# A change to a kernel

A Trainium2 kernel in raw Bass. Each change is traced through the code before it is run; then its result is given, and at the end why.

## The inputs

From the reference program:

~~~python
D_MODEL = 1024
BATCH = 1
SEQ = 1024
DEPTH = 1
DEC_BATCH = 8
DEC_SEQ = 1
PAST_LEN = 8192
PAGE_SIZE = 128
H_RET = 8
DK_RET = 64
DV_RET = 64
RET_WIDTH = H_RET * DV_RET
RET_CHUNK = 128
RET_ROPE_BASE = 10000.0
H_ATT = 8
HD_ATT = 64
ATT_WIDTH = H_ATT * HD_ATT
ATT_ROPE_THETA = 500000.0
ROT_DIMS = HD_ATT // 4
DILATIONS = ((128, 1), (512, 4), (2048, 16))
WINDOW_MAX = 2048
Q_BLOCK = 128
MIX_WIDTH = RET_WIDTH + ATT_WIDTH
PROJ_WIDTH = 4 * RET_WIDTH + 3 * ATT_WIDTH
PROJ_SPLITS = (RET_WIDTH, 2 * RET_WIDTH, 3 * RET_WIDTH, 4 * RET_WIDTH,
               4 * RET_WIDTH + ATT_WIDTH, 4 * RET_WIDTH + 2 * ATT_WIDTH)
D_FF = 2816
CONV_W = 3
PLE_DIM = 256
LN_EPS = 1e-5
ALPHA = (2 * DEPTH) ** 0.25
BETA = (8 * DEPTH) ** -0.25
kernel_name = "hymba_retnet_dilated_convffn_step"
_drawn_inputs = setup_inputs
def setup_inputs(seed: int = 0) -> dict:
    key = jax.random.key(seed)
    ks = jax.random.split(key, 22)
    f32 = jnp.float32
    win_buf = min(WINDOW_MAX, PAST_LEN)
    two_f = 2 * D_FF
    def nrm(k, shape, scale):
        return jax.random.normal(k, shape, f32) * scale
    return {
        'x_prompt': nrm(ks[0], (BATCH, SEQ, D_MODEL), 1.0),
        'x_sample': nrm(ks[1], (DEC_BATCH, DEC_SEQ, D_MODEL), 1.0),
        'cache_k_win': nrm(ks[2], (DEPTH, DEC_BATCH, win_buf, H_ATT, HD_ATT), 1.0),
        'cache_v_win': nrm(ks[3], (DEPTH, DEC_BATCH, win_buf, H_ATT, HD_ATT), 1.0),
        'state_ret': nrm(ks[4], (DEPTH, DEC_BATCH, H_RET, DK_RET, DV_RET), 0.5),
        'state_conv': nrm(ks[5], (DEPTH, DEC_BATCH, CONV_W - 1, two_f), 1.0),
        'p_prompt': nrm(ks[6], (DEPTH, BATCH, SEQ, PLE_DIM), 1.0),
        'p_sample': nrm(ks[7], (DEPTH, DEC_BATCH, DEC_SEQ, PLE_DIM), 1.0),
        'ln_in_g': 1.0 + nrm(ks[8], (D_MODEL,), 0.02),
        'ln_in_b': nrm(ks[9], (D_MODEL,), 0.02),
        'w_in': nrm(ks[10], (DEPTH, D_MODEL, PROJ_WIDTH), D_MODEL ** -0.5),
        'w_out': nrm(ks[11], (DEPTH, MIX_WIDTH, D_MODEL), BETA * MIX_WIDTH ** -0.5),
        'ln1_g': 1.0 + nrm(ks[12], (DEPTH, D_MODEL), 0.02),
        'ln1_b': nrm(ks[13], (DEPTH, D_MODEL), 0.02),
        'w_up': nrm(ks[14], (DEPTH, D_MODEL, two_f), D_MODEL ** -0.5),
        'conv_w': nrm(ks[15], (DEPTH, CONV_W, two_f), CONV_W ** -0.5),
        'conv_b': nrm(ks[16], (DEPTH, two_f), 0.02),
        'w_down': nrm(ks[17], (DEPTH, D_FF, D_MODEL), BETA * D_FF ** -0.5),
        'w_ple_gate': nrm(ks[18], (DEPTH, D_MODEL, D_MODEL), D_MODEL ** -0.5),
        'w_ple_proj': nrm(ks[19], (DEPTH, PLE_DIM, D_MODEL), BETA * PLE_DIM ** -0.5),
        'ln2_g': 1.0 + nrm(ks[20], (DEPTH, D_MODEL), 0.02),
        'ln2_b': nrm(ks[21], (DEPTH, D_MODEL), 0.02),
    }
def setup_inputs(seed=0):
    import zlib
    import numpy as np
    out = dict(_drawn_inputs(seed))
    spreads = {}
    factors = {'ln1_g': 2.824, 'ln1_b': 2.692, 'conv_b': 6.469, 'ln2_g': 2.943, 'ln2_b': 2.748}
    for name, (base, spread) in spreads.items():
        noise = np.random.default_rng([zlib.crc32(name.encode()), seed]).standard_normal(out[name].shape)
        drawn = base * np.exp(spread * noise) if base else spread * noise
        out[name] = __import__('jax').numpy.asarray(drawn.astype(out[name].dtype))
    for name, factor in factors.items():
        out[name] = (out[name] * factor).astype(out[name].dtype)
    return out
~~~

## The kernel

This version passes the check below. Parts that the changes do not touch are left out, as marked.

~~~python
from contextlib import ExitStack
import numpy as np
import concourse.bass as bass
from concourse import mybir
F32 = mybir.dt.float32
F16 = mybir.dt.float16
ALU = mybir.AluOpType
ACT = mybir.ActivationFunctionType
AX_X = mybir.AxisListType.X
ds = bass.ds
P = 128
D = 1024
SEQ = 1024
NB = 8
NT = SEQ // P
KD = D // P
H = 8
E = 64
HP = H // 2
HW = H * E
# ... lines 21 to 32 left out
BASE = 4
PASSES = ((0, 0), (0, 1), (1, 0))
def build(nc, x_prompt, x_sample, cache_k, cache_v, state_ret, state_conv, p_prompt, p_sample,
          ln_in_g, ln_in_b, w_in, w_out, ln1_g, ln1_b, w_up, conv_w, conv_b, w_down,
          w_ple_gate, w_ple_proj, ln2_g, ln2_b,
          c_ident, c_rope_ret, c_rope_att, c_decay, c_gq, c_kdec, c_gchunk, c_mask, c_gsample, c_own, c_sum,
          y_prompt, y_sample, kwin_p, vwin_p, ret_p, conv_p, kwin_s, vwin_s, ret_s, conv_s, debug=None):
    outer = ExitStack()
    with outer:
# ... lines 42 to 44 left out
        own, before = [], []
# ... lines 46 to 81 left out
        scratch = nc.dram_tensor("scratch", (7, NB, HW), F32, kind="Internal").ap()
# ... lines 83 to 85 left out
        w_in_v = w_in.rearrange("a (k p) (j h n) -> p (a k) j h n", p=P, j=7, n=P)
        proj = outer.enter_context(ExitStack())
        STG = sb(proj, "STG", [P, 2, 2, 512])
# ... lines 89 to 92 left out
        GQ = sb(tables, "R_GQ", [P, HP, P])
        KDEC = sb(tables, "R_KDEC", [P, HW])
        GCH = sb(tables, "R_GCH", [P, HP])
        with ExitStack() as st:
# ... lines 97 to 103 left out
            (const_in, stats_done, aggr_done, var_ready, rstd_ready, xn_ready, gained,
             h_ready, h_copied, turned, hi_ready, lo_ready, w_free, whi, tab_in) = sems(
                "const_in stats_done aggr_done var_ready rstd_ready xn_ready gained "
                    "h_ready h_copied turned hi_ready lo_ready w_free whi tab_in")
# ... lines 108 to 112 left out
            w_in_s = sems("w_in_s0 w_in_s1")
            with nc.Block() as block:
                @block.sync
                def _(sp):
                    sp.sem_inc(w_free, 2)
# ... lines 118 to 121 left out
                    def load_w(c):
                        sp.wait_ge(w_free, BASE + c + 1)
                        for k in range(2):
                            sp.dma_start(STG[:, c % 2, k].rearrange("p (j n) -> p j n", j=4),
                                         w_in_v[:, 2 * c + k, 0:4, 0, :]).then_inc(w_in_s[c % 2], 16)
# ... lines 127 to 131 left out
                    load_w(0)
                    load_w(1)
# ... lines 134 to 138 left out
                    load_w(2)
                    load_w(3)
# ... lines 141 to 149 left out
                def _(dve):
# ... lines 151 to 172 left out
                    def split(c):
                        dve.wait_ge(whi, BASE + c + 1)
                        nc.vector.scalar_tensor_tensor(WS[:, 0, 1, 2 * c:2 * c + 2], STG[:, c % 2], S_W,
                                                       WS[:, 0, 0, 2 * c:2 * c + 2], ALU.mult, ALU.subtract).then_inc(w_free, 1)
# ... lines 177 to 248 left out
                def _(act):
# ... lines 250 to 256 left out
                    def split(c):
                        act.wait_ge(w_in_s[c % 2], BASE + 32 * (c // 2) + 32)
                        nc.scalar.activation(WS[:, 0, 0, 2 * c:2 * c + 2], STG[:, c % 2], ACT.Copy,
# ... lines 260 to 277 left out
        with ExitStack() as st:
            STATE = sb(st, "STATE", [P, HP, P])
# ... lines 280 to 298 left out
            (z_ready, z_turned, v_ready, halves, rotated, qkt_ready, qg_ready, kg_ready, scored, sd_ready,
             out_ready, stats, stats_seen, aggr, var_ready, rstd_ready, state_ready, normed, r_ready, r_turned, rhi,
             rlo, pe_go, zs_out, w_free, whi, state_zero) = sems(
                "z_ready z_turned v_ready halves rotated qkt_ready qg_ready kg_ready scored sd_ready "
                    "out_ready stats stats_seen aggr var_ready rstd_ready state_ready normed r_ready r_turned rhi "
                    "rlo pe_go zs_out w_free whi state_zero")
            w_in_s = sems("w_in_s0 w_in_s1")
            def steps(body):
                def run(eng):
                    with eng.Fori(0, HP - 1) as p:
                        body(eng, p, False)
                    body(eng, HP - 1, True)
                return run
            def staggered(body):
                def run(eng):
                    body(eng, 0, "first")
                    with eng.Fori(1, HP - 1) as p:
                        body(eng, p, "middle")
                    body(eng, HP - 1, "last")
                    body(eng, HP, "after")
# ... lines 319 to 327 left out
            with nc.Block() as block:
                @block.sync
                def _(sp):
                    sp.sem_inc(w_free, 2)
                    def body(sp, p, last):
                        for c in range(4):
                            sp.wait_ge(w_free, BASE + 4 * p + c + 1)
                            for k in range(2):
                                if last:
                                    sp.dma_start(STG[:, c % 2, k, 0:384].rearrange("p (j n) -> p j n", j=3),
                                                 w_in_v[:, 2 * c + k, 4:7, 0, :]).then_inc(w_in_s[c % 2], 16)
                                else:
                                    sp.dma_start(STG[:, c % 2, k].rearrange("p (j n) -> p j n", j=4),
                                                 w_in_v[:, 2 * c + k, 0:4, p + 1, :]).then_inc(w_in_s[c % 2], 16)
                        sp.wait_ge(rotated, BASE + 18 * p + 18)
                        sp.wait_ge(v_ready, BASE + 9 * p + 9)
                        sp.dma_start(scratch[0:4, :, ds(p * P, P)].rearrange("j b n -> b j n"),
                                     ZS[:NB].rearrange("b (j n) -> b j n", j=4)).then_inc(zs_out, 16)
                    steps(body)(sp)
                    sp.wait_ge(state_ready, BASE + HP * NT)
# ... lines 348 to 350 left out
                    sp.wait_ge(zs_out, BASE + 16 * HP + 32)
                    clear_before(sp)
                @block.tensor
                def _(pe):
                    def body(pe, p, kind):
                        slot = p % 2
                        for s in range(nsteps(kind)):
                            if kind != "after":
                                n = P if s < NT else NB
                                if s == 0:
                                    pe.wait_ge(w_free, BASE + 4 * p + 2)
# ... lines 362 to 374 left out
                            if t is not None:
                                pe.wait_ge(rotated, BASE + 18 * q + 2 * t + 2)
# ... lines 377 to 381 left out
                            if t is not None:
                                pe.wait_ge(qkt_ready, BASE + 8 * q + t + 1)
                                pe.wait_ge(sd_ready, BASE + 8 * q + t)
                                for h in range(2):
                                    r = slice(h * E, (h + 1) * E)
# ... lines 387 to 410 left out
                def _(act):
                    def body(act, p, kind):
                        cols = 384 if kind == "last" else 512
                        for s in range(nsteps(kind)):
# ... lines 415 to 437 left out
                            if s in (1, 3, 5, 7) and kind != "after":
                                c = s // 2
                                act.wait_ge(w_in_s[c % 2], BASE + 64 * p + 32 * (c // 2) + 32)
                                if c == 0:
                                    act.wait_ge(z_ready, BASE + 9 * p)
                                nc.scalar.activation(WS[:, (p + 1) % 2, 0, 2 * c:2 * c + 2, 0:cols], STG[:, c % 2, :, 0:cols],
# ... lines 444 to 446 left out
                def _(dve):
                    nc.vector.memset(STATE[:], 0.0).then_inc(state_zero, 1)
                    dve.wait_ge(state_zero, BASE + 1)
                    def turn_pairs(p, s, n, out):
                        dve.wait_ge(z_ready, BASE + 9 * p + s + 1)
                        dve.wait_ge(rotated, BASE + 18 * p + 2 * s)
# ... lines 453 to 459 left out
                        nc.vector.tensor_tensor(o[:, :, 0], c[:, :, 0], d[:, :, 1], ALU.subtract).then_inc(rotated, 1)
                        nc.vector.tensor_tensor(o[:, :, 1], c[:, :, 1], d[:, :, 0], ALU.add).then_inc(rotated, 1)
                    def body(dve, p, kind):
                        cols = 384 if kind == "last" else 512
                        for s in range(nsteps(kind)):
# ... lines 465 to 473 left out
                            if t is not None:
                                dve.wait_ge(out_ready, BASE + 8 * q + t - 3)
                                dve.wait_ge(qkt_ready, BASE + 8 * q + t + 1)
                                dve.wait_ge(rotated, BASE + 18 * q + 2 * t + 2)
# ... lines 478 to 487 left out
                            if t is not None:
                                dve.wait_ge(out_ready, BASE + 8 * q + t + 1)
                                for h in range(2):
                                    r = slice(h * E, (h + 1) * E)
# ... lines 492 to 507 left out
                                                               MT[:, 0, qu, u * P:(u + 1) * P], ALU.mult, ALU.subtract).then_inc(rlo, 1)
                            if s in (1, 3, 5, 7) and kind != "after":
                                c = s // 2
                                dve.wait_ge(whi, BASE + 4 * p + c + 1)
                                nc.vector.scalar_tensor_tensor(WS[:, (p + 1) % 2, 1, 2 * c:2 * c + 2, 0:cols], STG[:, c % 2, :, 0:cols],
                                                               S_W, WS[:, (p + 1) % 2, 0, 2 * c:2 * c + 2, 0:cols],
                                                               ALU.mult, ALU.subtract).then_inc(w_free, 1)
                            if t is not None:
                                dve.wait_ge(rstd_ready, BASE + 8 * q + t + 1)
                                for h in range(2):
                                    nc.vector.tensor_scalar(RN[:, h * E:(h + 1) * E], OB[:, h * E:(h + 1) * E], MV[:, h, 0:1],
                                                            RSTD[:, h:h + 1], ALU.subtract, ALU.mult).then_inc(normed, 1)
                                dve.wait_ge(normed, BASE + 16 * q + 2 * t + 2)
                                dve.wait_ge(r_turned, BASE + 8 * q + t - 1)
                                nc.vector.tensor_tensor(R[:, t % 2], RN[:], G[:, t], ALU.mult).then_inc(r_ready, 1)
                    staggered(body)(dve)
                @block.gpsimd
                def _(pool):
                    count_from_base(pool)
                    with pool.Fori(0, HP * NT) as n:
                        pool.wait_ge(var_ready, BASE + n + 1)
                        nc.gpsimd.tensor_tensor(RSTD[:], VE[:], EPSC[:], ALU.pow).then_inc(rstd_ready, 1)
        tables.close()
        end_stage()
        stage[0] = "attention"
        with ExitStack() as st:
            NG = HP * (NT + 1)
            NA = HP * NT
            LS, LP = 2, 5
            S_P = 1024.0
            ROPE = sb(st, "ROPE", [P, NT + 1, 2, E // 8])
            MASK = sb(st, "MASK", [P, SEQ])
            T1 = sb(st, "T1", [P, 64])
            T2 = sb(st, "T2", [P, 64])
            QKV = sb(st, "QKV", [P, 4, 384])
            QK16 = sb(st, "QK16", [P, 2, 2, 256], F16)
            QKT = sb(st, "QKT", [P, 2, NT, 4, P], F16)
            V16 = (WS[:, 0, :, :, 384:512], sb(st, "V16", [P, 2, NT, P], F16))
            PR = sb(st, "PR", [P, 3, SEQ])
            P16 = sb(st, "P16", [P, 4, 2 * SEQ], F16)
            PRT = sb(st, "PRT", [P, 4, 2 * NT, P], F16)
            MX = sb(st, "MX", [P, 4])
            NMX = sb(st, "NMX", [P, 4])
            SUM = sb(st, "SUM", [P, 4])
            RCP = sb(st, "RCP", [P, 4])
            Z, OB = PS[:, 0:2], PS[:, 6:8]
            def S(h):
                return PS[:, 2 + 2 * h:4 + 2 * h].rearrange("p b n -> p (b n)")
            def tile_of(g):
                p, q = divmod(g, NT + 1)
                return (NT * p + q, p, q) if 0 <= g < NG and q < NT else (None, None, None)
            def reach(g, lag):
                i, p, q = tile_of(g - LS - 1)
                if i is not None:
                    return 2 * i + 2 - lag
                return 2 * sum(tile_of(j)[0] is not None for j in range(g - LS))
            def stored(g):
                return sum(48 if i % (NT + 1) == NT else 32 for i in range(g % 4, g, 4))
            (tab_in, z_ready, copied, halves, rotated, qk_hi, qk_lo, v_hi, v_lo, scored, masked, neg_ready, exp_ready, rcp_ready,
             p_hi, p_lo, o_ready, mhi, mlo, w_free, whi, scaled) = sems(
                "tab_in z_ready copied halves rotated qk_hi qk_lo v_hi v_lo scored masked neg_ready exp_ready rcp_ready "
                    "p_hi p_lo o_ready mhi mlo w_free whi scaled")
            w_in_s = sems("w_in_s0 w_in_s1")
            out_st = sems("out_st0 out_st1 out_st2 out_st3")
            qk_turned = sems("qk_turned0 qk_turned1")
            p_turned = sems("p_turned0 p_turned1 p_turned2 p_turned3")
            def split_of(g):
                p, s = divmod(g, NT + 1)
                if g >= NG:
                    return [(4 * (HP - 1) + k, HP - 1, k) for k in (4 + 2 * (g - NG), 5 + 2 * (g - NG)) if k < KD]
                if p == HP - 1:
                    return [(4 * p + s - 4, p, s - 4)] if 4 <= s < NT else []
                return [(4 * p + s // 2, p, s // 2)] if s in (1, 3, 5, 7) else []
            def weights(p, c):
                if p == HP - 1:
                    return WS[:, c // 4, :, 2 * (c % 4):2 * (c % 4) + 2], STG[:, c % 2]
                return WS[:, (p + 1) % 2, :, 2 * c:2 * c + 2, 0:384], STG[:, c % 2, :, 0:384]
            with nc.Block() as block:
                @block.sync
                def _(sp):
# ... lines 588 to 601 stand in the diff
                            sp.wait_ge(qk_lo, BASE + i + 1)
                            sp.wait_ge(qk_turned[i % 2], BASE + 16 * (i // 2))
# ... lines 604 to 625 stand in the diff
                            sp.wait_ge(p_lo, BASE + x + 1)
                            if i >= 2:
                                sp.wait_ge(o_ready, BASE + i - 1)
# ... lines 629 to 643 stand in the diff
                    clear_before(sp)
                @block.gpsimd
                def _(pool):
                    count_from_base(pool)
                    for g in range(NG):
                        i, p, q = tile_of(g)
                        if i is None:
                            continue
                        pool.wait_ge(rotated, BASE + 2 * g + 2)
                        if i >= 2:
                            pool.wait_ge(qk_turned[i % 2], BASE + 16 * (i // 2))
                        nc.gpsimd.tensor_scalar(QK16[:, i % 2, 0], QKV[:, g % 4, 0:256], 1.0, None, ALU.mult).then_inc(qk_hi, 1)
                        pool.wait_ge(qk_hi, BASE + i + 1)
                        nc.gpsimd.tensor_tensor(QK16[:, i % 2, 1], QKV[:, g % 4, 0:256], QK16[:, i % 2, 0], ALU.subtract).then_inc(qk_lo, 1)
                        if p >= 2:
                            pool.wait_ge(o_ready, BASE + NT * (p - 1))
                        nc.gpsimd.tensor_scalar(V16[p % 2][:, 0, q], QKV[:, g % 4, 256:384], 1.0, None, ALU.mult).then_inc(v_hi, 1)
                        pool.wait_ge(v_hi, BASE + i + 1)
                        nc.gpsimd.tensor_tensor(V16[p % 2][:, 1, q], QKV[:, g % 4, 256:384], V16[p % 2][:, 0, q], ALU.subtract).then_inc(v_lo, 1)
                @block.tensor
                def _(pe):
                    def project(g):
                        p, s = divmod(g, NT + 1)
                        n = P if s < NT else NB
                        if s == 0:
                            pe.wait_ge(w_free, BASE + 4 * p + 2)
                        if g >= 2:
                            pe.wait_ge(copied, BASE + g - 1)
                        for k in range(KD):
                            for a, b in PASSES:
                                mm = nc.tensor.matmul(Z[:n, g % 2, 0:384], HT[:, a, k, s * P:s * P + n],
                                                      WS[:, p % 2, b, k, 0:384], start=(k == 0 and (a, b) == (0, 0)),
                                                      stop=(k == KD - 1 and (a, b) == (1, 0)))
                        mm.then_inc(z_ready, 1)
                    def score(g):
                        i, p, q = tile_of(g)
                        if i is None:
                            return
                        pe.wait_ge(qk_turned[i % 2], BASE + 16 * (i // 2 + 1))
                        if i >= 1:
                            pe.wait_ge(qk_turned[(i - 1) % 2], BASE + 16 * ((i - 1) // 2 + 1))
                        pe.wait_ge(masked, BASE + 2 * i)
                        for c in range(q // 4 + 1):
                            n = min(4, q + 1 - 4 * c)
                            for a, b in PASSES:
                                for h in range(2):
                                    r = slice(h * E, (h + 1) * E)
                                    mm = nc.tensor.matmul(PS[:, 2 + 2 * h + c, 0:n * P], QKT[r, p % 2, q, 2 * a],
                                                          QKT[r, p % 2, 4 * c:4 * c + n, 2 * b + 1],
                                                          start=(a, b) == (0, 0), stop=(a, b) == (1, 0))
                        mm.then_inc(scored, 1)
                    def values(g):
                        i, p, q = tile_of(g)
                        if i is None:
                            return
                        for h in range(2):
                            x = 2 * i + h
                            pe.wait_ge(p_turned[x % 4], BASE + 16 * (x // 4 + 1))
                        pe.wait_ge(v_lo, BASE + i + 1)
                        if q % 4 == 0 and i >= 8:
                            pe.wait_ge(mlo, BASE + i // 4 - 1)
                        for kb in range(q + 1):
                            for a, b in PASSES:
                                for h in range(2):
                                    mm = nc.tensor.matmul(OB[h * E:(h + 1) * E, q // 4, (q % 4) * P:(q % 4 + 1) * P],
                                                          V16[p % 2][:, b, kb, h * E:(h + 1) * E],
                                                          PRT[:, (2 * i + h) % 4, a * (q + 1) + kb],
                                                          start=(kb == 0 and (a, b) == (0, 0)), stop=(kb == q and (a, b) == (1, 0)))
                        mm.then_inc(o_ready, 1)
                    for g in range(NG + LP):
                        if g < NG:
                            project(g)
                        score(g - LS)
# ... lines 717 to 722 stand in the diff
                        nc.scalar.activation(PR[:, x % 3, 0:w], PR[:, x % 3, 0:w], ACT.Exp, scale=ATT_SCALE,
                                             bias=NMX[:, x % 4:x % 4 + 1], accum_out=SUM[:, x % 4:x % 4 + 1]).then_inc(exp_ready, 1)
                    def high(x):
                        w = (x // 2 % NT + 1) * P
                        act.wait_ge(rcp_ready, BASE + x + 1)
                        if x >= 4:
                            act.wait_ge(p_turned[x % 4], BASE + 16 * (x // 4))
                        nc.scalar.activation(P16[:, x % 4, 0:w], PR[:, x % 3, 0:w], ACT.Identity,
                                             scale=RCP[:, x % 4:x % 4 + 1]).then_inc(p_hi, 1)
                    def soften(g):
                        i, p, q = tile_of(g - LS - 1)
                        if i is None:
                            for x in range(max(0, reach(g - 1, 1)), reach(g, 1)):
                                high(x)
                            return
                        for x in (2 * i, 2 * i + 1):
                            exponential(x)
                            if x > reach(g - 1, 1):
                                high(x - 1)
                    def split(g):
                        for n, p, c in split_of(g):
                            if p < HP - 1:
                                act.wait_ge(w_in_s[c % 2], BASE + 64 * p + 32 * (c // 2) + 32)
                            else:
                                act.wait_ge(w_in_s[c % 2], BASE + 64 * p + 16 * (c // 2) + 16)
                            act.wait_ge(z_ready, BASE + (NT + 1) * (p if c < 4 else HP))
                            if p == HP - 1:
                                act.wait_ge(o_ready, BASE + NT * p)
                            dst, src = weights(p, c)
                            nc.scalar.activation(dst[:, 0], src, ACT.Copy, scale=S_W).then_inc(whi, 1)
                    def copy(g):
                        if g >= NG:
                            return
                        s = g % (NT + 1)
                        n = P if s < NT else NB
                        act.wait_ge(z_ready, BASE + g + 1)
                        if g >= 4:
                            act.wait_ge(out_st[g % 4], BASE + stored(g))
                            act.wait_ge(v_lo, BASE + g - 3 - (g - 4) // (NT + 1) - (1 if (g - 4) % (NT + 1) == NT else 0))
                        nc.scalar.activation(QKV[:n, g % 4], Z[:n, g % 2, 0:384], ACT.Copy, scale=UNSCALE).then_inc(copied, 1)
                    def out(g):
                        i, p, q = tile_of(g)
                        if i is not None and q % 4 == 3:
                            act.wait_ge(o_ready, BASE + i + 1)
                            nc.scalar.activation(MT[:, 0, HP + p, (q - 3) * P:(q + 1) * P], OB[:, q // 4], ACT.Copy,
                                                 scale=S_ACT / S_P).then_inc(mhi, 1)
                    for g in range(NG + LP + 2):
# ... lines 770 to 775 stand in the diff
                    dve.wait_ge(tab_in, BASE + 32)
                    def mask(x):
                        w = (x // 2 % NT + 1) * P
                        dve.wait_ge(scored, BASE + x // 2 + 1)
                        dve.wait_ge(p_lo, BASE + x - 2)
                        nc.vector.tensor_tensor_reduce(
                            out=PR[:, x % 3, 0:w], in0=S(x % 2)[:, 0:w], in1=MASK[:, SEQ - w:SEQ], scale=1.0, scalar=3 * NEG,
                            op0=ALU.add, op1=ALU.max, accum_out=MX[:, x % 4:x % 4 + 1]).then_inc(masked, 1)
                        dve.wait_ge(masked, BASE + x + 1)
                        nc.vector.tensor_scalar(NMX[:, x % 4:x % 4 + 1], MX[:, x % 4:x % 4 + 1], -ATT_SCALE, None,
                                                ALU.mult).then_inc(neg_ready, 1)
                    def invert(x):
                        b = x % 4
                        dve.wait_ge(exp_ready, BASE + x + 1)
                        nc.vector.tensor_scalar(SUM[:, b:b + 1], SUM[:, b:b + 1], 1.0 / S_P, None, ALU.mult).then_inc(scaled, 1)
                        dve.wait_ge(scaled, BASE + x + 1)
                        nc.vector.reciprocal(RCP[:, b:b + 1], SUM[:, b:b + 1]).then_inc(rcp_ready, 1)
                    def low(x):
                        w = (x // 2 % NT + 1) * P
                        dve.wait_ge(rcp_ready, BASE + x + 1)
                        dve.wait_ge(p_hi, BASE + x + 1)
                        nc.vector.scalar_tensor_tensor(P16[:, x % 4, w:2 * w], PR[:, x % 3, 0:w], RCP[:, x % 4:x % 4 + 1],
                                                       P16[:, x % 4, 0:w], ALU.mult, ALU.subtract).then_inc(p_lo, 1)
                    def soften(g):
                        i, p, q = tile_of(g - LS - 1)
                        if i is None:
                            for x in range(max(0, reach(g - 1, 1)), reach(g, 1)):
                                invert(x)
                            for x in range(max(0, reach(g - 1, 2)), reach(g, 2)):
                                low(x)
                            return
                        for x in (2 * i, 2 * i + 1):
                            mask(x)
                            if x > max(0, reach(g - 1, 1)):
                                invert(x - 1)
                            if x > 1 + max(0, reach(g - 1, 2)):
                                low(x - 2)
                    def split(g):
                        for n, p, c in split_of(g):
                            dve.wait_ge(whi, BASE + n + 1)
                            dst, src = weights(p, c)
                            nc.vector.scalar_tensor_tensor(dst[:, 1], src, S_W, dst[:, 0], ALU.mult, ALU.subtract).then_inc(w_free, 1)
                    def rotate(g):
                        if g >= NG:
                            return
                        s = g % (NT + 1)
                        n = P if s < NT else NB
                        dve.wait_ge(copied, BASE + g + 1)
                        dve.wait_ge(rotated, BASE + 2 * g)
                        o = QKV[:n, g % 4, 0:256].rearrange("p (g e) -> p g e", g=4)
                        z = o[:, :, 0:16].rearrange("p g (a e) -> p g a e", a=2)
                        c, d = (x[:n].rearrange("p (g a e) -> p g a e", a=2, e=8) for x in (T1, T2))
                        for j, dst in ((0, c), (1, d)):
                            nc.vector.tensor_tensor(dst, z, ROPE[:n, s, j].unsqueeze(1).unsqueeze(1).broadcast_to([n, 4, 2, 8]),
                                                    ALU.mult).then_inc(halves, 1)
                        dve.wait_ge(halves, BASE + 2 * g + 2)
                        nc.vector.tensor_tensor(o[:, :, 0:8], c[:, :, 0], d[:, :, 1], ALU.subtract).then_inc(rotated, 1)
                        nc.vector.tensor_tensor(o[:, :, 8:16], c[:, :, 1], d[:, :, 0], ALU.add).then_inc(rotated, 1)
                    def out(g):
                        i, p, q = tile_of(g)
                        if i is not None and q % 4 == 3:
                            dve.wait_ge(mhi, BASE + i // 4 + 1)
                            w = MT[:, :, HP + p, (q - 3) * P:(q + 1) * P]
                            nc.vector.scalar_tensor_tensor(w[:, 1], OB[:, q // 4], S_ACT / S_P, w[:, 0], ALU.mult,
                                                           ALU.subtract).then_inc(mlo, 1)
                    for g in range(NG + LP + 2):
                        soften(g)
                        split(g)
                        out(g - LP - 1)
                        rotate(g)
        proj.close()
        end_stage()
        stage[0] = "samples"
        R8 = NB * H
        PAT = 3
        LOG3 = float(np.log(3.0)) / ATT_SCALE
        with ExitStack() as st:
            ROW = sb(st, "ROW", [P, 7, E])
            GAM = sb(st, "GAM", [P, 1])
            OWN = sb(st, "OWN", [P, H])
# ... lines 856 to 884 left out
            def mix_parts(odd, j):
                r = slice(odd * E, (odd + 1) * E)
                src = MPS[r, j * R8:(j + 1) * R8].rearrange("p (b k t) -> p t k b", b=NB, t=2)[:, odd]
                return src, MTS[r, :, j * HP:(j + 1) * HP]
# ... lines 889 to 896 left out
            with nc.Block() as block:
                @block.sync
                def _(sp):
                    def load_k(b):
# ... lines 901 to 903 left out
                        sp.dma_start(QB[:, b], scratch[4, b:b + 1].broadcast_to([P, HW])).then_inc(k_in[b % 2], 16)
# ... lines 905 to 916 left out
                    for half in range(2):
                        r = slice(half * R8, (half + 1) * R8)
                        d = slice(half * E // 2, (half + 1) * E // 2)
                        sp.dma_start(GAM[r], c_gsample, allow_slow_non_contiguous=True).then_inc(ss_in, 16)
                        sp.dma_start(ROW[r], scratch.rearrange("j b (h e) -> (b h) j e", e=E)).then_inc(row_in, 16)
                        sp.dma_start(QKH[r], scratch[0:2].rearrange("j b (h e) -> (b h) j e", e=E)[:, :, d]).then_inc(ss_in, 16)
# ... lines 923 to 1056 left out
        with ExitStack() as st:
            WG = sb(st, "WG", [P, 2, KD + PLE // P, D], F16)
            STG = sb(st, "STG", [P, 2, D])
# ... lines 1060 to 1074 left out
            w_in_s = sems("w_in_s0 w_in_s1")
# ... lines 1076 to 1079 left out
            UP = STG[:].rearrange("p a (k n) -> p (a k) n", n=2 * P)
            with nc.Block() as block:
                @block.sync
                def _(sp):
                    for j, v in ((0, ln1_g), (1, ln1_b)):
                        sp.dma_start(LNP[:, j], v.broadcast_to([P, D])).then_inc(ln_in, 16)
                    for c, src in enumerate(chunks):
                        if c >= 2:
                            sp.wait_ge(wlo, BASE + c - 1)
                        sp.dma_start(STG[:, c % 2], src).then_inc(w_in_s[c % 2], 16)
# ... lines 1090 to 1162 left out
                def _(act):
                    def split(c, u, i):
                        act.wait_ge(w_in_s[u], BASE + 16 * i + 16)
                        nc.scalar.activation(WG[:, 0, c], STG[:, u], ACT.Copy, scale=S_W).then_inc(whi, 1)
# ... lines 1167 to 1215 left out
                def _(dve):
                    def split(c):
                        dve.wait_ge(whi, BASE + c + 1)
                        nc.vector.scalar_tensor_tensor(WG[:, 1, c], STG[:, c % 2], S_W, WG[:, 0, c], ALU.mult,
# ... lines 1220 to 1587 left out
def constants():
# ... lines 1589 to 1601 left out
    head = 2 * np.arange(HP)[None, :] + (np.arange(P) // E)[:, None]
# ... lines 1603 to 1613 left out
_INS = ['x_prompt', 'x_sample', 'cache_k_win', 'cache_v_win', 'state_ret', 'state_conv', 'p_prompt', 'p_sample',
        'ln_in_g', 'ln_in_b', 'w_in', 'w_out', 'ln1_g', 'ln1_b', 'w_up', 'conv_w', 'conv_b', 'w_down',
# ... lines 1616 to 1635 left out
~~~

## The check

Each version is built for the chip and then run in the instruction-level simulator with its race detector on. The run must end, and the outputs must be finite and agree with the reference within bounds. A version can fail by a data race, a semaphore race, a deadlock, NaN or inf, wrong values, a read of memory that it has not written, or a refusal by the build. The simulator fills memory that was never written with NaN and refuses most reads of bytes that still belong to an earlier tile. The race detector takes semaphore waits and drains, with what follows from them, as order. Queue order serves between TensorE's matmuls and transposes, except in the row-tile case below; on another engine it does not order a compute instruction's write after an earlier compute instruction's read, whatever the distance. It also counts as data races, when nothing orders them, two engines on one PSUM bank and 32-partition quadrant, reads included; two matmuls from different row tiles of one tiling mode into one bank and quadrant; and two Pool instructions in which different Q7 cores both read or both write the same 16 partitions, the cores being counted from each operand's start partition. A wait on an engine's compute instruction covers its earlier compute instructions. Most reads of SBUF or PSUM bytes last written under another tensor's name are refused, padding included.

## Change 1, to the kernel above

~~~diff
--- before.py
+++ after.py
@@ -588,14 +588,6 @@
                     sp.sem_inc(w_free, 2)
                     for dst, src in ((ROPE, c_rope_att), (MASK, c_mask)):
                         sp.dma_start(dst[:], src).then_inc(tab_in, 16)
-                    def load_w(p, c):
-                        sp.wait_ge(w_free, BASE + 4 * p + c + 1)
-                        if p == HP - 1:
-                            sp.dma_start(STG[:, c % 2], w_out[0, c * P:(c + 1) * P].rearrange("p (c n) -> p c n", c=2)).then_inc(w_in_s[c % 2], 16)
-                            return
-                        for k in range(2):
-                            sp.dma_start(STG[:, c % 2, k, 0:384].rearrange("p (j n) -> p j n", j=3),
-                                         w_in_v[:, 2 * c + k, 4:7, p + 1, :]).then_inc(w_in_s[c % 2], 16)
                     def turn_qk(g):
                         i, p, q = tile_of(g)
                         if i is not None:
@@ -604,22 +596,6 @@
                             if p >= 2:
                                 sp.wait_ge(scored, BASE + NT * (p - 1))
                             sp.dma_start_transpose(QKT[:, p % 2, q], QK16[:, i % 2].rearrange("p a n -> p (a n)")).then_inc(qk_turned[i % 2], 16)
-                    def store(g):
-                        if not 0 <= g < NG:
-                            return
-                        p, s = divmod(g, NT + 1)
-                        sp.wait_ge(rotated, BASE + 2 * g + 2)
-                        for j, pr, sm in ((1, kwin_p, kwin_s), (2, vwin_p, vwin_s)):
-                            cols = slice(j * P, (j + 1) * P)
-                            if s < NT:
-                                sp.dma_start(pr.rearrange("a b (t p) h e -> p (a b t) (h e)", p=P)[:, s, p * P:(p + 1) * P],
-                                             QKV[:, g % 4, cols]).then_inc(out_st[g % 4], 16)
-                            else:
-                                sp.dma_start(sm.rearrange("a b t h e -> (a b t) (h e)")[:, p * P:(p + 1) * P],
-                                             QKV[:NB, g % 4, cols]).then_inc(out_st[g % 4], 16)
-                        if s == NT:
-                            sp.dma_start(scratch[4:7, :, p * P:(p + 1) * P].rearrange("j b n -> b j n"),
-                                         QKV[:NB, g % 4].rearrange("b (j n) -> b j n", j=3)).then_inc(out_st[g % 4], 16)
                     def turn_p(g):
                         for x in range(max(0, reach(g - 1, 2)), reach(g, 2)):
                             i, q = x // 2, x // 2 % NT
@@ -629,15 +605,7 @@
                             sp.dma_start_transpose(PRT[:, x % 4, 0:2 * (q + 1)],
                                                    P16[:, x % 4, 0:2 * (q + 1) * P]).then_inc(p_turned[x % 4], 16)
                     for g in range(NG + LP + 2):
-                        p, s = divmod(g, NT + 1)
                         turn_qk(g - 1)
-                        store(g - 1)
-                        if g < NG:
-                            for c in ({0: (0, 1), 5: (2,), 6: (3,), 7: (4,), 8: (5,)} if p == HP - 1 else {0: (0, 1), 2: (2,), 4: (3,)}).get(s, ()):
-                                load_w(p, c)
-                        if g == NG + 1:
-                            load_w(HP - 1, 6)
-                            load_w(HP - 1, 7)
                         turn_p(g)
                     for u in range(4):
                         sp.wait_ge(out_st[u], BASE + stored(NG + u))
@@ -717,6 +685,38 @@
                         values(g - LP)
                 @block.scalar
                 def _(act):
+                    def load_w(p, c):
+                        act.wait_ge(w_free, BASE + 4 * p + c + 1)
+                        if p == HP - 1:
+                            act.dma_start(STG[:, c % 2], w_out[0, c * P:(c + 1) * P].rearrange("p (c n) -> p c n", c=2)).then_inc(w_in_s[c % 2], 16)
+                            return
+                        for k in range(2):
+                            act.dma_start(STG[:, c % 2, k, 0:384].rearrange("p (j n) -> p j n", j=3),
+                                         w_in_v[:, 2 * c + k, 4:7, p + 1, :]).then_inc(w_in_s[c % 2], 16)
+                    def store(g):
+                        if not 0 <= g < NG:
+                            return
+                        p, s = divmod(g, NT + 1)
+                        act.wait_ge(rotated, BASE + 2 * g + 2)
+                        for j, pr, sm in ((1, kwin_p, kwin_s), (2, vwin_p, vwin_s)):
+                            cols = slice(j * P, (j + 1) * P)
+                            if s < NT:
+                                act.dma_start(pr.rearrange("a b (t p) h e -> p (a b t) (h e)", p=P)[:, s, p * P:(p + 1) * P],
+                                             QKV[:, g % 4, cols]).then_inc(out_st[g % 4], 16)
+                            else:
+                                act.dma_start(sm.rearrange("a b t h e -> (a b t) (h e)")[:, p * P:(p + 1) * P],
+                                             QKV[:NB, g % 4, cols]).then_inc(out_st[g % 4], 16)
+                        if s == NT:
+                            act.dma_start(scratch[4:7, :, p * P:(p + 1) * P].rearrange("j b n -> b j n"),
+                                         QKV[:NB, g % 4].rearrange("b (j n) -> b j n", j=3)).then_inc(out_st[g % 4], 16)
+                    def loads(g):
+                        p, s = divmod(g, NT + 1)
+                        if g < NG:
+                            for c in ({0: (0, 1), 5: (2,), 6: (3,), 7: (4,), 8: (5,)} if p == HP - 1 else {0: (0, 1), 2: (2,), 4: (3,)}).get(s, ()):
+                                load_w(p, c)
+                        if g == NG:
+                            load_w(HP - 1, 6)
+                            load_w(HP - 1, 7)
                     def exponential(x):
                         w = (x // 2 % NT + 1) * P
                         act.wait_ge(neg_ready, BASE + x + 1)
@@ -770,6 +770,8 @@
                         soften(g)
                         split(g)
                         out(g - LP - 1)
+                        store(g - 1)
+                        loads(g)
                         copy(g)
                 @block.vector
                 def _(dve):
~~~

### Trace

1. Hunks in order.
 - Hunk 1 (sync): removes `load_w` from SP. It touches `STG` slots `c % 2`, `w_free` and `w_in_s[c % 2]`.
 - Hunk 2 (sync): removes `store` from SP. It touches `QKV[:, g % 4]`, `rotated`, `out_st[g % 4]`, the K/V window outputs and `scratch[4:7]`.
 - Hunk 3 (sync): removes the calls. SP keeps `turn_qk(g - 1)`, `turn_p(g)` and the final `out_st` waits. The loads of chunks 6 and 7 had stood at `g == NG + 1`.
 - Hunk 4 (scalar): adds `load_w` and `store` with `act.`, plus `loads(g)`, where chunks 6 and 7 now go at `g == NG`.
 - Hunk 5 (scalar): after `soften`, `split` and `out` it calls `store(g - 1)`, `loads(g)`, then `copy(g)`.

2. Legality. The DMAs are plain fp32 copies between DRAM and SBUF with no cast, and innermost runs are 128 or 512 elements. The Trainium skill's DMA page says ACT, like SP, issues HWDGE DMAs and that plain copies belong there. Both transposing calls, `sp.dma_start_transpose` for QKT and PRT, stay on SP. The same page warns about two transposing streams, and says a transpose beside ordinary DMAs needs nothing. No new tensor appears.

3. Is each load issued on ACT before the split that waits for it? Within one g, `split(g)` precedes `loads(g)`, so the load must belong to an earlier g.
 - p=0..2: loads c=0,1 at s=0, c=2 at s=2, c=3 at s=4. Splits run at s=1,3,5,7. Every load is earlier.
 - p=3: loads c=0,1 at s=0, 2 at s=5, 3 at s=6, 4 at s=7, 5 at s=8. Splits c=0..3 run at s=4..7, so c=2 splits at s=6 after its load at s=5, and c=3 at s=7 after s=6.
 - NG = 4*9 = 36. `split_of(36)` gives c=4,5, loaded at g=34 and 35. `split_of(37)` gives c=6,7, now loaded at g=36.
 Left at `NG + 1`, chunks 6 and 7 would have sat behind the split that needs them. The new `if g == NG:` avoids that.

4. Can `act.wait_ge(w_free, BASE + 4 * p + c + 1)` block ACT on work that needs later ACT work? `sp.sem_inc(w_free, 2)` makes the count above BASE 2 plus completed splits.
 - p=0, c=0,1 need 1 and 2: no split.
 - p=0, c=2 at g=2 needs 3: split 0, issued by DVE at g=1.
 - p=1, c=1 at g=9 needs 6: splits 0..3, the last at g=7.
 - p=3: c=2 at g=32 needs 15, so split 12 (g=31); c=3 at g=33 needs split 13 (g=32); c=4 at g=34 needs split 14; c=5 at g=35 needs split 15 (g=34).
 - c=6 and 7 at g=36 need 19 and 20, so splits 16 and 17, which DVE issues at g=36.
 The last pair is closest. ACT's `split(36)` has already issued both `whi` increments. DVE reaches its `split(36)` after `soften(36)` and `rotate(35)`. That rotate needs `copied` 36, from ACT's `copy(35)`. DVE's `soften(36)` needs `exp_ready` and `p_hi` from ACT's `soften(36)`, already passed. No later ACT instruction is needed.

5. Does DVE's `soften(g)` ever need ACT beyond its own `soften(g)`? For tile i, DVE runs mask(2i), invert(2i-1), low(2i-2), mask(2i+1), invert(2i), low(2i-1); for the first tile of a pair it runs only mask(2i), mask(2i+1), invert(2i). Where it runs, the last low needs `p_hi` for 2i-1. ACT runs exponential(2i), high(2i-1), exponential(2i+1), high(2i), without high(2i-1) for the first tile of a pair. All lie in the same g. On empty tiles both use the `reach` ranges with lag 1 for exp/high/invert, and lag 2 for low, so low trails high.

6. Can `act.wait_ge(rotated, BASE + 2 * g + 2)` in `store(g - 1)` deadlock? At ACT iteration g it needs DVE's rotate(g-1), which follows DVE soften(g-1), split(g-1) and out(g-7).
 - rotate(g-1) needs `copied` g, supplied by `copy(g-1)` in ACT's previous iteration.
 - split(g-1) needs `whi` and out(g-7) needs `mhi`, both from ACT iteration g-1.
 - mask in soften(g-1) handles tile position g-4, scored in PE iteration g-2. There `project(g-2)` waits `copied` g-3, from copy(g-4).
 - That score also needs `qk_turned` from SP iteration g-3, which needs Pool's `qk_lo`, hence rotate(g-4).
 Everything lies behind ACT. First trips: at g=0 store(-1) returns; at g=1 store(0) needs `rotated` 2, fed by copy(0).

7. Deep waits already on ACT, now with stores and loads behind them. At p=3, s=4 (g=31), `act.wait_ge(o_ready, BASE + NT * p)` needs 24. Tile 23 is at position 25, so values(25) runs in PE iteration 30. project(30) needs copy(28); score(28), tile 25, needs `masked` 50, from soften(30) for tile 24 at position 27. turn_p for x=46,47 happens at SP g=29, where `tile_of(26)` is empty and reach gives 2*24 = 48. Its `p_lo` 48 comes from DVE soften(29). ACT has passed soften(31) by then, so there is no cycle.

8. Does `copy(g)` still receive its stores? `act.wait_ge(out_st[g % 4], BASE + stored(g))` needs stores g-4, g-8, and so on. store(g-4) is issued in ACT iteration g-3. Example g=12: stored(12) sums i=0,4,8, where i=8 is the sample tile: 32+32+48 = 112. store(8) issues three DMAs of 16, so the count agrees.

9. Data order for the DMAs, since ACT queue order proves no completion. For `QKV`, K columns are covered by `rotated`. V columns were written by ACT's own `copy`, and DVE's rotation waited for `copied`, so the `rotated` wait carries that order. Overwriting slot g % 4 waits on `out_st` at full count. For `STG`, slot c % 2 is rewritten only after `w_free` for chunk c-2, incremented by the DVE split, which waited `whi` from ACT's read. Both readers are covered.

10. Semaphore counts. On `w_in_s[c % 2]`, p<3 adds 2*16 per chunk and two chunks per parity, so 64 per p; p=3 adds 16 each. For p=3, c=6 the wait is 192+48+16 = 256 beyond BASE, matching 192 plus four loads. The later load of a parity waits on `w_free` behind the split that consumed the former, so increments cannot mix. `out_st[g % 4]`: store(g) follows copy(g), which waited for store(g-4). `w_free` at BASE+1 and BASE+2 needs SP's 2 as well as the base; with BASE = 4 neither addition alone reaches 5, and the first DVE increment depends on these loads. The body of `count_from_base` is left out; PE already waits on `w_free` at BASE+2.

11. Did SP's transposes lean on the removed `rotated` or `w_free` waits? `turn_qk` waits `qk_lo`, earlier `qk_turned`, and for p>=2 `scored`, which covers the readers of `QKT[:, p % 2]`. `turn_p` waits `p_lo`, and for i>=2 `o_ready` i-1, covering tile i-2, the previous user of `PRT[:, x % 4]`. Both stand alone.

12. The end. The last store, store(35), issues at ACT g=36. SP's final `sp.wait_ge(out_st[u], BASE + stored(NG + u))` sums i=u..35 on each slot, so `scratch[4:7]` and the window outputs have landed before SP reaches `clear_before(sp)`. What that clears is left out, but its call and the waits before it are unchanged.

13. Weighing. No fault was found. The riskiest new access is the ACT load of chunks 6 and 7 into `STG`. It is closed by `if g == NG:` placing it before `split(37)`, and by `w_free` 19 and 20 coming from DVE splits whose `whi` ACT has already issued. The forecast is a pass.

Verdict before the run: it passes the check (chance of passing: 90 in 100).

### Result

The version passed the check. It also gave the right result on a Trainium2 chip.

## Why change 1 passed

A near version deadlocked:

~~~text
DeadlockException: Deadlock detected!
simulate(): machine quiescent with 9 timeline(s) still parked — deadlock:
  Core 0: ACT waits for an instruction of its own.
  The program has branches, so an instruction said to be still to come may never run.
  Core 0: ACT is stuck at I-7464 (EventSemaphore, just before kernel.py:752): attention_w_in_s0 (Sem174) is 244 and must be >= 260. ACT I-7471 (DMACopy, kernel.py:691) would add 16, but comes 4 instructions after this wait, on the same engine.
[cut]
~~~

From that version to this one:

~~~diff
--- before.py
+++ after.py
@@ -715,5 +715,5 @@
                             for c in ({0: (0, 1), 5: (2,), 6: (3,), 7: (4,), 8: (5,)} if p == HP - 1 else {0: (0, 1), 2: (2,), 4: (3,)}).get(s, ()):
                                 load_w(p, c)
-                        if g == NG + 1:
+                        if g == NG:
                             load_w(HP - 1, 6)
                             load_w(HP - 1, 7)
~~~

The weak point is weight chunks 6 and 7 of the last pair. Once ACT issues the loads itself, each load must precede ACT's own wait for it. Inside one trip `split(g)` runs before `loads(g)`, and `split_of(37)` returns these two chunks. `if g == NG:` issues them at g=36, one trip earlier. The load's own waits, `w_free` BASE+19 and BASE+20, need DVE splits 16 and 17, whose `whi` increments ACT has already issued in `split(36)`.

The near version differs only in `if g == NG + 1:`, so both loads sit behind `split(37)`. Its message shows this. The wait for chunk 6 is BASE + 64·3 + 16·3 + 16 = 4 + 256 = 260. The semaphore holds 244 = 4 + 192 + 48, lacking exactly one load of 16. The missing I-7471 "comes 4 instructions after this wait, on the same engine". The `NG + 1` position was harmless while SP issued the loads, because SP does not execute ACT's split wait.

The deciding rule comes from the code's order and the message: an in-order engine cannot pass a wait that only its own later DMA can satisfy.

The trace in hindsight. The forecast was right. Step 3 decided it: it placed the loads of chunks 6 and 7 at g=36 against `split_of(37)`, and said that at `NG + 1` they "would have sat behind the split that needs them", which the near run confirms. Step 10's 256 beyond BASE is the message's 260.

Step 5 has one slip: on an empty tile ACT runs only `high` over its `reach` range and no `exponential`, so "exp" does not belong in its "lag 1 for exp/high/invert". Its conclusion, that DVE's `soften(g)` needs nothing of ACT beyond ACT's own `soften(g)`, is not affected.

Step 10 left the body of `count_from_base` open, and step 12 what `clear_before` clears. The pass settles both for the checker. The chip run gave the right result.

To carry over. When DMA loads move onto the engine that also waits for them, list for every chunk the loop trip of its load and of its consuming wait, tail trips included. Check that the load comes first in that engine's order and that its own waits need nothing issued later there.
